# A change to a kernel

A Trainium2 kernel in Tile. Each change is traced through the code before it is run; then its result is given, and at the end why.

## The inputs

From the reference program:

~~~python
D_MODEL = 1024
BATCH = 1
SEQ = 512
DEPTH = 2
GRID_W = 64
CTX_LEN = 256
HEAD_DIM = 64
N_Q_HEADS = 8
N_KV_HEADS = 2
ATTN_WIDTH = N_Q_HEADS * HEAD_DIM
KV_WIDTH = 2 * N_KV_HEADS * HEAD_DIM
CONV_CH = D_MODEL - ATTN_WIDTH
CONF_K = 31
ROPE_AXIS_DIM = HEAD_DIM // 2
ROPE_THETA = 10000.0
Q_BLOCK = 128
EVEN_IN = ATTN_WIDTH + KV_WIDTH + 2 * CONV_CH
SC_K = 3
N_EXPERTS = 16
EC_CAPACITY = 2
EXPERT_FF = 1024
N_MOD = 6
EPS = 1e-6
N_EVEN = (DEPTH + 1) // 2
N_ODD = DEPTH // 2
kernel_name = "hybrid_attn_conformer_shortconv_ec_moe_dit"
_drawn_inputs = setup_inputs
def setup_inputs(seed: int = 0) -> dict:
    key = jax.random.key(seed)
    ks = iter(jax.random.split(key, 32))
    def nrm(shape, s):
        return jax.random.normal(next(ks), shape, jnp.float32) * s
    def gain(shape):
        return 1.0 + nrm(shape, 0.1)
    L, D, E, F = DEPTH, D_MODEL, N_EXPERTS, EXPERT_FF
    return {
        "x": nrm((BATCH, SEQ, D), 1.0),
        "c": nrm((BATCH, D), 1.0),
        "ctx": nrm((BATCH, CTX_LEN, D), 1.0),
        "c_ctx": nrm((D,), 1.0),
        "ada_w": nrm((L, D, N_MOD * D), 0.5 * D ** -0.5),
        "ada_b": nrm((L, N_MOD * D), 0.1),
        "norm1_g": gain((L, D)),
        "norm2_g": gain((L, D)),
        "ev_w_in": nrm((N_EVEN, D, EVEN_IN), D ** -0.5),
        "ev_q_g": gain((N_EVEN, HEAD_DIM)),
        "ev_k_g": gain((N_EVEN, HEAD_DIM)),
        "ev_conv_w": nrm((N_EVEN, CONF_K, CONV_CH), CONF_K ** -0.5),
        "ev_conv_b": nrm((N_EVEN, CONV_CH), 0.02),
        "ev_ln_g": gain((N_EVEN, CONV_CH)),
        "ev_ln_b": nrm((N_EVEN, CONV_CH), 0.02),
        "ev_w_out": nrm((N_EVEN, ATTN_WIDTH + CONV_CH, D), (ATTN_WIDTH + CONV_CH) ** -0.5),
        "sc_w_in": nrm((N_ODD, D, 3 * D), D ** -0.5),
        "sc_conv_w": nrm((N_ODD, SC_K, D), SC_K ** -0.5),
        "sc_w_out": nrm((N_ODD, D, D), D ** -0.5),
        "moe_w_r": nrm((L, D, E), D ** -0.5),
        "moe_w_gate": nrm((L, E, D, F), D ** -0.5),
        "moe_w_up": nrm((L, E, D, F), D ** -0.5),
        "moe_w_down": nrm((L, E, F, D), F ** -0.5),
        "final_g": gain((D,)),
    }
def setup_inputs(seed=0):
    import zlib
    import numpy as np
    out = dict(_drawn_inputs(seed))
    spreads = {}
    factors = {'ctx': 5.438,
     'ev_q_g': 8.0,
     'ev_k_g': 8.0,
     'ev_conv_b': 8.0,
     'ev_ln_g': 2.944,
     'ev_ln_b': 8.0}
    for name, (base, spread) in spreads.items():
        noise = np.random.default_rng([zlib.crc32(name.encode()), seed]).standard_normal(out[name].shape)
        drawn = base * np.exp(spread * noise) if base else spread * noise
        out[name] = jnp.asarray(drawn.astype(out[name].dtype))
    for name, factor in factors.items():
        out[name] = (out[name] * factor).astype(out[name].dtype)
    return out
~~~

## The kernel

This version passes the check below. Parts that the changes do not touch are left out, as marked.

~~~python
from contextlib import ExitStack
import concourse.bass as bass
import concourse.tile as tile
from concourse import mybir
from concourse.masks import make_identity
from concourse._compat import with_exitstack
F32 = mybir.dt.float32
F32R = mybir.dt.float32r
I32 = mybir.dt.int32
U32 = mybir.dt.uint32
AF = mybir.ActivationFunctionType
OP = mybir.AluOpType
AX = mybir.AxisListType
D = 1024
S = 512
KD = D // 128
NT = S // 128
NCTX = 2
NE = 16
EPS = 1e-6
TAPS = 31
PADW = 544
@with_exitstack
def backbone(ctx, tc, x, c, cx, c_ctx, ada_w, ada_b, norm1_g, norm2_g, ev_w_in, ev_q_g, ev_k_g,
             ev_conv_w, ev_conv_b, ev_ln_g, ev_ln_b, ev_w_out, sc_w_in, sc_conv_w, sc_w_out,
             moe_w_r, moe_w_gate, moe_w_up, moe_w_down, final_g, rope_cos, rope_sin, out):
    nc = tc.nc
    pe, act, dve, pool = nc.tensor, nc.scalar, nc.vector, nc.gpsimd
    ctx.enter_context(tc.manual_schedule())
    keep = ctx.enter_context(tc.tile_pool(name="keep", bufs=1))
    ringp = ctx.enter_context(tc.tile_pool(name="ringp", bufs=4))
    bigp = ctx.enter_context(tc.tile_pool(name="bigp", bufs=9))
    wp = ctx.enter_context(tc.tile_pool(name="wp", bufs=3))
    tp = ctx.enter_context(tc.tile_pool(name="tp", bufs=7))
    cp = ctx.enter_context(tc.tile_pool(name="cp", bufs=6))
    pp = ctx.enter_context(tc.tile_pool(name="pp", bufs=6))
    sp = ctx.enter_context(tc.tile_pool(name="sp", bufs=4))
    psum = ctx.enter_context(tc.tile_pool(name="psum", bufs=1, space=bass.MemoryType.PSUM))
    cnt = [0]
    def nm(p):
        cnt[0] += 1
        return f"{p}{cnt[0]}"
    def T(shape, dt=F32):
        return tp.tile(shape, dt, tag="t", name=nm("t"))
    def BIG(shape, dt=F32):
        return bigp.tile(shape, dt, tag="big", name=nm("big"))
    def W(shape, dt=F32):
        return wp.tile(shape, dt, tag="w", name=nm("w"))
    def P3(shape, dt=F32):
        return pp.tile(shape, dt, tag="p", name=nm("p"))
    def C4(shape, dt=F32):
        return cp.tile(shape, dt, tag="c", name=nm("c"))
    def RING(shape):
        return ringp.tile(shape, F32, tag="ring", name=nm("ring"))
    slots = [0]
    def SLOT(shape):
        slots[0] += 1
        i = (slots[0] - 1) % 14
        return RING(shape) if i < 4 else W(shape) if i < 7 else BIG(shape)
    def PA(shape):
        return psum.tile(shape, F32, tag="pa", name=nm("pa"), bufs=2)
    def PB(shape):
        return psum.tile(shape, F32, tag="pb", name=nm("pb"), bufs=4)
    def SM(shape, dt=F32, tag="sm", bufs=24):
        return sp.tile(shape, dt, tag=tag, name=nm("sm"), bufs=bufs)
    def K(shape, name, dt=F32):
        return keep.tile(shape, dt, tag=name, name=name)
    def bcast_rows(src, n):
        return bass.AP(tensor=src.tensor, offset=src.offset, ap=[[0, 128], [1, n]])
    hall = K([128, NT, D], "hall")
    h = [hall[:, t] for t in range(NT)]
    for t in range(NT):
        nc.sync.dma_start(h[t], x[0, t * 128:(t + 1) * 128, :])
    va = T([128, 128])
    act.dma_start(va[0:96], ada_b.rearrange("l (j p) -> (l j) p", p=128))
    act.dma_start(va[96:112], norm1_g.rearrange("l (j p) -> (l j) p", p=128))
# ... lines 77 to 86 left out
    qkg = K([128, 128], "qkg")
    pool.dma_start(qkg[:, 0:64], bcast_rows(ev_q_g, 64))
    pool.dma_start(qkg[:, 64:128], bcast_rows(ev_k_g, 64))
    cst = K([128, 2, NT, 32], "cst")
    pool.dma_start(cst[:, 0], rope_cos.rearrange("(t p) f -> p t f", p=128))
    pool.dma_start(cst[:, 1], rope_sin.rearrange("(t p) f -> p t f", p=128))
    wr = K([128, 2, KD, NE], "wr")
    for l in range(2):
        pool.dma_start(wr[:, l], moe_w_r[l].rearrange("(k p) e -> p k e", p=128))
    wra = K([128, KD, 32], "wra")
    pool.memset(wra, 0.0)
    ident = K([128, 128], "ident")
    make_identity(nc, ident)
    ones = K([128, 128], "ones")
    dve.memset(ones, 1.0)
    G5 = K([128, D], "G5")
    iota = K([128, S], "iota")
    pool.iota(iota, pattern=[[1, S]], base=0, channel_multiplier=0, allow_small_or_imprecise_dtypes=True)
    def vec_T(src, n, name):
        p = PB([128, 128])
        pe.transpose(p[:, 0:n], src[0:n, :], ident[0:n, 0:n])
        dst = K([128, n], name)
        dve.tensor_copy(dst, p[:, 0:n])
        return dst
# ... lines 111 to 118 left out
    def ada_finish(l, r, ps):
        st = T([128, 4, 128])
        act.copy(st, ps.rearrange("p (a b) -> p a b", b=128))
        pt = PB([128, 4, 4, 32])
        for cb in range(4):
            pe.transpose(pt[:, cb], st[:, cb, :], ident)
        for b in range(2 if l == 0 and r == 0 else 1):
            dve.tensor_tensor(
                mT[l][b][:, r * 16:(r + 1) * 16].rearrange("p (g a) -> p a g", a=4),
                pt[:, :, :, b],
                vaT[:, l * 48 + r * 16:l * 48 + (r + 1) * 16].rearrange("p (g a) -> p a g", a=4),
                op=OP.add)
    def ada_chunk(l, r, k):
        w = RING([128, 2048])
        nc.sync.dma_start(w, ada_w[l, k * 128:(k + 1) * 128, r * 2048:(r + 1) * 2048])
        return w
    def ada_vec_steps(l, rounds):
        for r in rounds:
            acc = [C4([128, 512]) for _ in range(4)]
            for k in range(KD):
                w = ada_chunk(l, r, k)
                for g in range(4):
                    wg = w[:, g * 512:(g + 1) * 512]
                    if k == 0:
                        dve.tensor_scalar(acc[g], wg, csil[:, k, 0:1], None, op0=OP.mult)
                    else:
                        dve.scalar_tensor_tensor(acc[g], wg, csil[:, k, 0:1], acc[g], op0=OP.mult, op1=OP.add)
                yield
            yield
            ps = PB([128, 512])
            for g in range(4):
                pe.matmul(ps[32 * g:32 * g + 32, :], ones[:, 0:32], acc[g], start=True, stop=True,
                          tile_position=(0, 32 * g))
            ada_finish(l, r, ps)
    def ada_steps(jobs, ahead):
        ws = {}
        ps = None
        for i, (l, r, k) in enumerate(jobs):
            for n in range(i, min(i + ahead + 1, len(jobs))):
                if n not in ws:
                    ws[n] = ada_chunk(*jobs[n])
            w = ws.pop(i)
            if k == 0:
                ps = PB([128, 512])
            for g in range(4):
                pe.matmul(ps[32 * g:32 * g + 32, :], csil[:, k, :], w[:, g * 512:(g + 1) * 512],
                          start=(k == 0), stop=(k == KD - 1), tile_position=(0, 32 * g))
            if k == KD - 1:
                ada_finish(l, r, ps)
            yield
    def mod_scale(l, b, g0, s0, name):
        a = K([128, KD], name)
        dve.scalar_tensor_tensor(a, mT[l][b][:, s0 * 8:s0 * 8 + 8], 1.0, vaT[:, g0:g0 + 8],
                                 op0=OP.add, op1=OP.mult)
        return a
    def row_bcast(col, dst):
        for half in range(2):
            p = PB([128, 4, 128])
            for j in range(4):
                dg = T([128, 128])
                dve.tensor_scalar(dg, ident, col[:, half * 4 + j:half * 4 + j + 1], None, op0=OP.mult)
                pe.matmul(p[:, j], ones, dg, start=True, stop=True)
            act.copy(dst[half], p.rearrange("p a b -> p (a b)"))
    def gate_rows(l):
        G2 = [C4([128, 512]) for _ in range(2)]
        row_bcast(mT[l][0][:, 16:24], G2)
        return G2
    def router_setup(l):
        a2 = mod_scale(l, 0, 112 + l * 8, 4, f"a2_{l}")
        sh2 = mT[l][0][:, 24:32]
        for k in range(KD):
            pool.tensor_scalar(wra[:, k, 0:NE], wr[:, l, k], a2[:, k:k + 1], None, op0=OP.mult)
        pc = PB([128, NE])
        for k in range(KD):
            pe.matmul(pc, sh2[:, k:k + 1].to_broadcast([128, 128]), wr[:, l, k], start=(k == 0), stop=(k == KD - 1))
        cb = SM([128, NE])
        dve.tensor_copy(cb, pc)
        return a2, sh2, cb
    def newton(v, ss, inv, n):
        dve.tensor_scalar(v, ss, inv, EPS, op0=OP.mult, op1=OP.add)
        ii = SM([128, n], I32, tag=f"nt{n}", bufs=4)
        dve.tensor_scalar(ii, v.bitcast(I32), 1, None, op0=OP.logical_shift_right)
        y = SM([128, n], tag=f"nt{n}", bufs=4)
        dve.tensor_scalar(y.bitcast(I32), ii, -1.0, float(0x5F3759DF), op0=OP.mult, op1=OP.add)
        dve.tensor_scalar(v, v, -0.5, None, op0=OP.mult)
        t = SM([128, n], tag=f"nt{n}", bufs=4)
        for _ in range(3):
            dve.tensor_tensor(t, y, y, op=OP.mult)
            dve.tensor_tensor(t, t, v, op=OP.mult)
            dve.scalar_tensor_tensor(y, t, 1.5, y, op0=OP.add, op1=OP.mult)
        return y
    def rms_rstd(tiles):
        n = len(tiles)
        ss = SM([128, n])
        for i, a in enumerate(tiles):
            junk = PA([128, D])
            act.activation(junk, a, AF.Square, accum_out=ss[:, i:i + 1])
        v = SM([128, n], tag=f"nt{n}", bufs=4)
        return newton(v, ss, 1.0 / D, n)
    def normalise(tiles, dst):
        rstd = rms_rstd(tiles)
        for i, a in enumerate(tiles):
            dve.tensor_scalar(dst[i], a, rstd[:, i:i + 1], None, op0=OP.mult)
    def split(hi, lo, src):
        act.copy(hi, src)
        pool.tensor_tensor(lo, src, hi.bitcast(F32), op=OP.subtract)
    def norm_T(xr, n, a, sh, hi, lo, hook=None, ks=range(KD), lag=2):
        w = n * 128
        for k in ks:
# ... lines 228 to 236 left out
        if hook:
            for k in range(KD - lag, KD):
                hook(k)
    def mm3(o, terms, first=True, last=True):
        n = len(terms)
        for i, (ah, al, bh, bl) in enumerate(terms):
            pe.matmul(o, ah, bh, start=first and i == 0, stop=False)
            pe.matmul(o, ah, bl, start=False, stop=False)
            pe.matmul(o, al, bh, start=False, stop=last and i == n - 1)
    def load_piece(src, c0, slot=None):
        w = (slot or RING)([128, KD, 256])
        nc.sync.dma_start(w, src[:, c0:c0 + 256].rearrange("(k p) n -> p k n", p=128))
        return w
    def split_cols(w, j):
        hl = W([128, 2, KD, 128], F32R)
        split(hl[:, 0], hl[:, 1], w[:, :, j * 128:(j + 1) * 128])
        return hl[:, 0], hl[:, 1]
    def split_rows(w, kh):
        hl = W([128, 2, 4, 256], F32R)
        split(hl[:, 0], hl[:, 1], w[:, kh * 4:(kh + 1) * 4, :])
        return hl[:, 0], hl[:, 1]
    def run_units(units, ahead=2, done=None):
        done = done or {}
        for i in range(min(ahead, len(units))):
            if i not in done:
                done[i] = units[i][0]()
        for i, (_, run) in enumerate(units):
            if i + ahead < len(units):
                done[i + ahead] = units[i + ahead][0]()
            run(done.pop(i))
    def chan_mm(p, w, Hh, Hl, mid=None):
        for kh in range(2):
            mm3(p, [(w[0][:, k], w[1][:, k], Hh[k], Hl[k]) for k in range(kh * 4, kh * 4 + 4)],
                first=(kh == 0), last=(kh == 1))
            if kh == 0 and mid:
                mid()
    def tok_mm(p, w, kh, Zh, Zl, n, mid=None):
        for t in range(n):
            ts_ = slice(t * 128, (t + 1) * 128)
            mm3(p[:, t], [(Zh[kh * 4 + k][:, ts_], Zl[kh * 4 + k][:, ts_], w[0][:, k], w[1][:, k])
                          for k in range(4)], first=(kh == 0 and t % 2 == 0), last=(kh == 1 and t % 2 == 1))
# ... lines 278 to 280 left out
    for _ in ada_steps([(0, 0, k) for k in range(KD)], 0):
        pass
    adas = ada_steps([(0, r, k) for r in (1, 2) for k in range(KD)] + [(1, 0, k) for k in range(KD)], 2)
    def fill(n):
        for _ in range(n):
            next(adas, None)
# ... lines 287 to 294 left out
    hnh = [BIG([128, 4, S], F32R) for _ in range(2)]
    hnl = [BIG([128, 4, S], F32R) for _ in range(2)]
    Hh = [hnh[k // 4][:, k % 4] for k in range(KD)]
    Hl = [hnl[k // 4][:, k % 4] for k in range(KD)]
    raws = {"u0": pu0, "g0": pg0}
    first = {}
    def first_mm(p, w):
        def f(k):
            mm3(p, [(w[0][:, k], w[1][:, k], Hh[k], Hl[k])], first=(k == 0), last=(k == KD - 1))
        return f
# ... lines 305 to 309 left out
    def conv_steps():
        for j in range(4):
            while gpads[j] is None:
                yield
            pair = [C4([128, S]), C4([128, S])]
            gp = gpads[j]
            accs[j] = pair[0]
            dve.tensor_scalar(pair[0], gp[:, 0:S], vcT[:, j:j + 1], vbT[:, j:j + 1], op0=OP.mult, op1=OP.add)
            dve.tensor_scalar(pair[1], gp[:, 1:1 + S], vcT[:, 4 + j:5 + j], None, op0=OP.mult)
            yield
            for k in range(2, TAPS):
                acc = pair[k % 2]
                dve.scalar_tensor_tensor(acc, gp[:, k:k + S], vcT[:, k * 4 + j:k * 4 + j + 1], acc,
                                         op0=OP.mult, op1=OP.add)
                yield
            dve.tensor_tensor(pair[0], pair[0], pair[1], op=OP.add)
            yield
    conv = conv_steps()
    def taps(n):
        for _ in range(n):
            next(conv, None)
    qt = BIG([128, NT, 512])
    kvt = BIG([128, NT + NCTX, 256])
    ck = {}
    def need(name, c0):
        def f():
            raws[name] = load_piece(win, c0)
        return f
    def glu_units(j):
        def run_u(w):
            if j == 0:
                ck["u"] = first_p
                return
            ck["u"] = PB([128, S])
            chan_mm(ck["u"], w, Hh, Hl)
        def run_g(w):
            psg = PB([128, S])
            chan_mm(psg, w, Hh, Hl)
            sg = T([128, S])
            act.activation(sg, psg, AF.Sigmoid)
            gp = gpads[j] = C4([128, PADW])
            pool.memset(gp[:, 0:15], 0.0)
            pool.memset(gp[:, 15 + S:PADW], 0.0)
            dve.tensor_tensor(gp[:, 15:15 + S], ck["u"], sg, op=OP.mult)
        return [(lambda: split_cols(raws[f"u{j // 2}"], j % 2), run_u),
                (lambda: split_cols(raws[f"g{j // 2}"], j % 2), run_g)]
    def ctx_prep():
        xc = BIG([128, 2, D])
        xc1 = [xc[:, t] for t in range(NCTX)]
        normalise(hch, xc1)
        ck["h"] = BIG([128, KD, 256], F32R)
        ck["l"] = BIG([128, KD, 256], F32R)
        def flip_ctx(k):
            norm_T(xc1, NCTX, ac, mT[0][1][:, 0:8], lambda k: ck["h"][:, k], lambda k: ck["l"][:, k], ks=[k])
        return [lambda k=k: flip_ctx(k) for k in range(KD)]
    def kv_unit(kh):
        def run(w):
            if kh == 0:
                ck["p"] = PA([128, NT, 256])
                ck["c"] = PA([128, NCTX, 256])
            tok_mm(ck["p"], w, kh, Hh, Hl, NT)
            tok_mm(ck["c"], w, kh, [ck["h"][:, k] for k in range(KD)], [ck["l"][:, k] for k in range(KD)], NCTX)
            if kh == 1:
                act.copy(kvt[:, 0:NT], ck["p"])
                act.copy(kvt[:, NT:NT + NCTX], ck["c"])
        return (lambda: split_rows(raws["kv"], kh), run)
    def q_unit(i, kh):
        def run(w):
            if kh == 0:
                ck["p"] = PA([128, NT, 256])
            tok_mm(ck["p"], w, kh, Hh, Hl, NT)
            if kh == 1:
                act.copy(qt[:, :, i * 256:(i + 1) * 256], ck["p"])
        return (lambda: split_rows(raws[f"q{i}"], kh), run)
    rs = {}
    def head_rstd(tag, srcs, nhead):
        n = len(srcs) * nhead
        ss = SM([128, n], tag=f"ss{tag}", bufs=1)
        for t, a in enumerate(srcs):
            sq = T([128, nhead, 64])
            act.activation(sq, a.rearrange("p (a b) -> p a b", b=64), AF.Square)
            dve.tensor_reduce(ss[:, t * nhead:(t + 1) * nhead], sq, axis=AX.X, op=OP.add)
        vv = SM([128, n], tag=f"nt{tag}", bufs=1)
        rs[tag] = SM([128, n], tag=f"rs{tag}", bufs=1)
        dve.tensor_copy(rs[tag], newton(vv, ss, 1.0 / 64, n))
    def k_stats():
        head_rstd("k", [kvt[:, t, 0:128] for t in range(NT + NCTX)], 2)
    def q_stats(half):
        head_rstd(f"q{half}", [qt[:, t, half * 256:(half + 1) * 256] for t in range(NT)], 4)
    tabs = []
    def rope_tables():
        for i in range(2):
            tb = G5[:, i * 512:(i + 1) * 512].rearrange("p (a b c) -> p a b c", a=4, b=NT)
            g1 = qkg[:, i * 64:i * 64 + 32]
            g2 = qkg[:, i * 64 + 32:i * 64 + 64]
            for n_, (cs, g) in enumerate(((0, g1), (1, g2), (0, g2), (1, g1))):
                pool.tensor_tensor(tb[:, n_], cst[:, cs], g[:, None, :].to_broadcast([128, NT, 32]), op=OP.mult)
            tabs.append(tb)
    def rope(x1, x2, tb, u, d1, d2):
        pool.tensor_tensor(u[0], x1, tb[0], op=OP.mult)
        pool.tensor_tensor(u[1], x2, tb[1], op=OP.mult)
        pool.tensor_tensor(u[2], x2, tb[2], op=OP.mult)
        pool.tensor_tensor(u[3], x1, tb[3], op=OP.mult)
        pool.tensor_tensor(d1, u[0], u[1], op=OP.subtract)
        pool.tensor_tensor(d2, u[2], u[3], op=OP.add)
    KT = [BIG([128, 2, NT * 128 + NCTX * 128], F32R) for _ in range(2)]
    QT = [BIG([128, 4, S], F32R) for _ in range(2)]
    NK = NT + NCTX
    def k_prep():
        kn = P3([128, NK, 2, 64])
        dve.tensor_tensor(kn, kvt[:, :, 0:128].rearrange("p t (a b) -> p t a b", b=64),
                          rs["k"].rearrange("p (t a) -> p t a", a=2)[:, :, :, None].to_broadcast([128, NK, 2, 64]),
                          op=OP.mult)
        kr = P3([128, NK, 2, 64])
        dve.tensor_tensor(kr[:, NT:].rearrange("p t a b -> p (t a) b"), kn[:, NT:].rearrange("p t a b -> p (t a) b"),
                          qkg[:, 64:128][:, None, :].to_broadcast([128, 2 * NCTX, 64]), op=OP.mult)
        for a in range(2):
            u = T([128, 4, NT, 32])
            rope(kn[:, 0:NT, a, 0:32], kn[:, 0:NT, a, 32:64], [tabs[1][:, i] for i in range(4)],
                 [u[:, i] for i in range(4)], kr[:, 0:NT, a, 0:32], kr[:, 0:NT, a, 32:64])
        def halves_k(t):
            k2 = T([128, 2, 2, 2, 64], F32R)
            src = kr[:, t][:, :, None, :].to_broadcast([128, 2, 2, 64])
            dve.tensor_copy(k2[:, :, 0], src)
            dve.tensor_tensor(k2[:, :, 1], src, k2[:, :, 0].bitcast(F32), op=OP.subtract)
            return lambda: flip_k(t, k2)
        def flip_k(t, k2):
            p = PB([128, 2, 2, 128])
            for kv in range(2):
                for i in range(2):
                    pe.transpose(p[:, kv, i], k2[:, kv, i].bitcast(F32).rearrange("p a b -> p (a b)"), ident)
            for kv in range(2):
                act.copy(KT[kv][:, :, t * 128:(t + 1) * 128], p[:, kv])
        return [lambda t=t: halves_k(t) for t in range(NK)]
    def q_prep(t, half):
        hs = slice(half * 4, half * 4 + 4)
        qq = P3([128, 2, 4, 64])
        qn, qr = qq[:, 0], qq[:, 1]
        dve.tensor_tensor(qn, qt[:, t].rearrange("p (a b) -> p a b", b=64)[:, hs],
                          rs[f"q{half}"][:, t * 4:t * 4 + 4][:, :, None].to_broadcast([128, 4, 64]), op=OP.mult)
        u = T([128, 4, 4, 32])
        rope(qn[:, :, 0:32], qn[:, :, 32:64], [tabs[0][:, i, t][:, None, :].to_broadcast([128, 4, 32]) for i in range(4)],
             [u[:, i] for i in range(4)], qr[:, :, 0:32], qr[:, :, 32:64])
        def halves_q():
            q2 = T([128, 4, 2, 64], F32R)
            dve.tensor_copy(q2[:, :, 0], qr)
            dve.tensor_tensor(q2[:, :, 1], qr, q2[:, :, 0].bitcast(F32), op=OP.subtract)
            return lambda: flip_q(q2)
        def flip_q(q2):
            p = PB([128, 4, 128])
            for i in range(4):
                pe.transpose(p[:, i], q2[:, i].bitcast(F32).rearrange("p a b -> p (a b)"), ident)
            act.copy(QT[half][:, :, t * 128:(t + 1) * 128], p)
        return halves_q
    units = (glu_units(0) + glu_units(1) + [kv_unit(0), kv_unit(1), q_unit(0, 0), q_unit(0, 1)] + glu_units(2)
             + [q_unit(1, 0), q_unit(1, 1)] + glu_units(3))
    later = []
    def advance(limit=None):
        todo = later[:limit]
        del later[:len(todo)]
        new = []
        for f in todo:
            g = f()
            if g:
                new += g if isinstance(g, list) else [g]
        later.extend(new)
    hooks = {0: [need("kv", 512), ctx_prep], 1: [need("q0", 0), rope_tables], 3: [need("u1", 1024)],
             4: [need("g1", 1536)], 5: [k_stats, k_prep], 6: [need("q1", 256)],
             7: [lambda: q_stats(0), lambda: q_prep(0, 0), lambda: q_prep(1, 0)],
             8: [lambda: q_prep(2, 0), lambda: q_prep(3, 0)],
             11: [lambda: q_stats(1)], 12: [lambda: q_prep(0, 1), lambda: q_prep(1, 1)]}
    def wrap(i, u):
        def run(w):
            fill(1)
            u[1](w)
            advance(4)
            for f in hooks.get(i, []):
                g = f()
                if g:
                    later.extend(g if isinstance(g, list) else [g])
            taps(9 if i < 12 else 5)
        return (u[0], run)
    run_units([wrap(i, u) for i, u in enumerate(units)], done=first)
    mh = BIG([128, 4, S], F32R)
    ml = BIG([128, 4, S], F32R)
    gh = BIG([128, 4, S], F32R)
    gl = BIG([128, 4, S], F32R)
    def ln_steps():
        pm = PB([128, S])
        for j in range(4):
            pe.matmul(pm, ones, accs[j], start=(j == 0), stop=(j == 3))
        yield
        pv = None
        for j in range(4):
            dve.scalar_tensor_tensor(accs[j], pm, -1.0 / S, accs[j], op0=OP.mult, op1=OP.add)
            if j % 2:
                yield
        pv = PB([128, S])
        for j in range(4):
            sq = T([128, S])
            act.activation(sq, accs[j], AF.Square)
            pe.matmul(pv, ones, sq, start=(j == 0), stop=(j == 3))
            if j % 2:
                yield
        vv, yy, t2 = (T([128, S]) for _ in range(3))
        dve.tensor_scalar(vv, pv, 1.0 / S, EPS, op0=OP.mult, op1=OP.add)
        dve.tensor_scalar(t2.bitcast(I32), vv.bitcast(I32), 1, None, op0=OP.logical_shift_right)
        yield
        dve.tensor_scalar(yy.bitcast(I32), t2.bitcast(I32), -1.0, float(0x5F3759DF), op0=OP.mult, op1=OP.add)
        dve.tensor_scalar(vv, vv, -0.5, None, op0=OP.mult)
        yield
        for _ in range(3):
            dve.tensor_tensor(t2, yy, yy, op=OP.mult)
            yield
            dve.tensor_tensor(t2, t2, vv, op=OP.mult)
            dve.scalar_tensor_tensor(yy, t2, 1.5, yy, op0=OP.add, op1=OP.mult)
            yield
        for j in range(4):
            dve.tensor_tensor(accs[j], accs[j], yy, op=OP.mult)
            yield
        yield "tail"
        for j in range(4):
            act.activation(accs[j], accs[j], AF.Silu, scale=vbT[:, 4 + j:5 + j], bias=vbT[:, 8 + j:9 + j])
            act.copy(gh[:, j], accs[j])
            dve.tensor_tensor(gl[:, j], accs[j], gh[:, j].bitcast(F32), op=OP.subtract)
    ln = ln_steps()
    steps = [(pr, t, hh) for pr in range(4) for t in range(NT) for hh in (2 * pr, 2 * pr + 1)]
    st = {}
    sums = {}
    def score(i):
        pr, t, hh = steps[i]
        ts_ = slice(t * 128, (t + 1) * 128)
        if i % 8 == 0:
            sums[pr] = SM([128, 8], tag="sums", bufs=2)
        s_ = PA([128, 2, 512])
        sf = s_.rearrange("p a b -> p (a b)")[:, 0:NK * 128]
        for b0, b1 in ((0, 512), (512, NK * 128)):
            for n_ in range(2):
                pe.matmul(sf[:, b0:b1], QT[hh // 4][:, hh % 4, ts_], KT[pr // 2][:, n_, b0:b1],
                          start=(n_ == 0), stop=(n_ == 1))
        st_ = SM([128, 2], bufs=8, tag="soft")
        dve.tensor_reduce(st_[:, 0:1], sf, axis=AX.X, op=OP.max)
        dve.tensor_scalar(st_[:, 1:2], st_[:, 0:1], -0.125, None, op0=OP.mult)
        st[i] = (sf, st_)
    def expo(i):
        pr = steps[i][0]
        sf, st_ = st[i]
        p_ = P3([128, NK * 128])
        act.activation(p_, sf, AF.Exp, scale=0.125, bias=st_[:, 1:2], accum_out=sums[pr][:, i % 8:i % 8 + 1])
        st[i] = [p_, None]
    def flip(i):
        p_ = st[i][0]
        pt = P3([128, NK, 128])
        p1 = PB([128, 4, 128])
        for kt in range(4):
            pe.transpose(p1[:, kt], p_[:, kt * 128:(kt + 1) * 128], ident)
        act.copy(pt[:, 0:4], p1)
        p2 = PB([128, 2, 128])
        for kt in range(2):
            pe.transpose(p2[:, kt], p_[:, (4 + kt) * 128:(5 + kt) * 128], ident)
        act.copy(pt[:, 4:6], p2)
        st[i][1] = pt
    pos = {}
    def apply_v(i):
        pr, t, hh = steps[i]
        kv = pr // 2
        if t == 0:
            pos[pr] = PB([128, S])
        po = pos[pr]
        ts_ = slice(t * 128, (t + 1) * 128)
        for kt in range(NK):
            for n_ in range(2):
                pe.matmul(po[64 * n_:64 * n_ + 64, ts_], kvt[:, kt, 128 + kv * 64:192 + kv * 64],
                          st[i - 1 + n_][1][:, kt], start=(kt == 0), stop=(kt == NK - 1),
                          tile_position=(0, 64 * n_))
        if t == NT - 1:
            rinv = SM([128, 8], tag="rinv", bufs=2)
            dve.reciprocal(rinv, sums[pr])
            rw = T([128, NT, 2, 64])
            dve.tensor_copy(rw, rinv.rearrange("p (q a) -> p q a", a=2)[:, :, :, None].to_broadcast([128, NT, 2, 64]))
            rr = PB([128, S])
            for q in range(NT):
                pe.matmul(rr[:, q * 128:(q + 1) * 128], rw[:, q].rearrange("p a b -> p (a b)"), ident,
                          start=True, stop=True)
            rb = T([128, S])
            act.copy(rb, rr)
            o = T([128, S])
            dve.tensor_tensor(o, po, rb, op=OP.mult)
            act.copy(mh[:, pr], o)
            dve.tensor_tensor(ml[:, pr], o, mh[:, pr].bitcast(F32), op=OP.subtract)
    ns = len(steps)
    wout = {}
    score(0)
    score(1)
    fill(2)
    expo(0)
    tail = False
    for i in range(ns):
        if i + 1 < ns:
            expo(i + 1)
        if i + 2 < ns:
            score(i + 2)
        flip(i)
        if i and i % 2 == 0:
            apply_v(i - 1)
        advance(1)
        if i % 2 and i < 12:
            fill(1)
        if i in (3, 5):
            later.append(q_prep(i // 2 + 1, 1))
        if i < 14:
            taps(2)
        if i == 14:
            taps(124)
        if i >= 14 and not tail:
            tail = next(ln) == "tail"
        if i == 20:
            wout["G2"] = gate_rows(0)
        if i == 21:
            wout["r"] = router_setup(0)
        if i == 24:
            wout[0] = load_piece(ev_w_out[0], 0)
            wout[1] = load_piece(ev_w_out[0], 256)
            wout["s"] = {n_: split_rows(wout[n_], 0) for n_ in range(2)}
    apply_v(ns - 1)
    fill(48)
    for _ in ln:
        pass
    def out_proj(l, wout, zh, zl, ow, G2, before=(), done=None):
        ssp = SM([128, 4, NT], tag="ssp", bufs=1)
        pa = {}
        ps = {}
        def unit(i, kh):
            def prep():
                if i not in ow:
                    ow[i] = load_piece(wout, i * 256)
                return split_rows(ow[i], kh)
            def run(w):
                cs = slice(i * 256, (i + 1) * 256)
                if kh == 0:
                    pa[i] = PA([128, NT, 256])
                tok_mm(pa[i], w, kh, zh, zl, NT)
                for f, j in after.get((i, kh), ()):
                    f(j)
                if kh == 0:
                    return
                o = [T([128, 2, 256]) for _ in range(2)]
                for th in range(2):
                    dve.tensor_tensor(o[th], pa[i][:, 2 * th:2 * th + 2],
                                      G2()[i // 2][:, (i % 2) * 256:(i % 2) * 256 + 256][:, None, :].to_broadcast([128, 2, 256]), op=OP.mult)
                    dve.tensor_tensor(hall[:, 2 * th:2 * th + 2, cs], hall[:, 2 * th:2 * th + 2, cs], o[th],
                                      op=OP.add)
                    for t in (2 * th, 2 * th + 1):
                        act.activation(o[th][:, t % 2], h[t][:, cs], AF.Square, accum_out=ssp[:, i, t:t + 1])
            return prep, run
        hT = {}
        def logits_flip(i):
            for k in (2 * i, 2 * i + 1):
                p = PB([128, S])
                for t in range(NT):
                    pe.transpose(p[:, t * 128:(t + 1) * 128], h[t][:, k * 128:(k + 1) * 128], ident)
                hT[k] = T([128, S])
                (act.copy if k % 2 else dve.tensor_copy)(hT[k], p)
        def logits_mm(i):
            if i == 0:
                ps["l"] = PB([128, 128])
            pl = ps["l"]
            for k in (2 * i, 2 * i + 1):
                for t in range(NT):
                    pe.matmul(pl[32 * t:32 * t + 32, :], wra[:, k], hT[k][:, t * 128:(t + 1) * 128],
                              start=(k == 0), stop=(k == KD - 1), tile_position=(0, 32 * t))
        after = {(1, 1): [(logits_flip, 0)], (2, 0): [(logits_mm, 0), (logits_flip, 1)], (3, 0): [(logits_mm, 1)],
                 (3, 1): [(logits_flip, 2)]}
# ... lines 683 to 686 left out
        return ssp, ps["l"]
    zh = [mh[:, k] for k in range(4)] + [gh[:, k] for k in range(4)]
    zl = [ml[:, k] for k in range(4)] + [gl[:, k] for k in range(4)]
    route0 = out_proj(0, ev_w_out[0], zh, zl, {0: wout[0], 1: wout[1]}, lambda: wout["G2"],
                      done=wout["s"])
    def moe(l, setup, route):
        a2, sh2, cb = setup
        ssp, pl = route
        lg = T([128, 128])
        act.copy(lg, pl)
        pt = PB([128, NT, 32])
        pe.transpose(pt.rearrange("p a b -> p (a b)"), lg, ident)
        ss = SM([128, NT])
        dve.tensor_reduce(ss, ssp.rearrange("p a b -> p b a"), axis=AX.X, op=OP.add)
        rstd = newton(SM([128, NT], tag="nt4", bufs=4), ss, 1.0 / D, NT)
        lt = SM([128, NT, NE], tag="af", bufs=2)
        dve.tensor_tensor(lt, pt[:, :, 0:NE], rstd[:, :, None].to_broadcast([128, NT, NE]), op=OP.mult)
        dve.tensor_tensor(lt, lt, cb[:, None, :].to_broadcast([128, NT, NE]), op=OP.add)
        mx = SM([128, NT])
        dve.tensor_reduce(mx, lt, axis=AX.X, op=OP.max)
        af = SM([128, NT, NE], tag="af", bufs=2)
        dve.tensor_tensor(af, lt, mx[:, :, None].to_broadcast([128, NT, NE]), op=OP.subtract)
        act.activation(af, af, AF.Exp)
        sm = SM([128, NT])
        dve.tensor_reduce(sm, af, axis=AX.X, op=OP.add)
        rc = SM([128, NT])
        dve.reciprocal(rc, sm)
        dve.tensor_tensor(af, af, rc[:, :, None].to_broadcast([128, NT, NE]), op=OP.mult)
        pq = PB([128, S])
        for t in range(NT):
            pe.transpose(pq[0:NE, t * 128:(t + 1) * 128], af[:, t], ident)
        work = [T([128, S]) for _ in range(2)]
        dve.tensor_copy(work[0][0:NE], pq[0:NE])
        xr = [BIG([128, 2, D]) for _ in range(2)]
        xr2 = [xr[t // 2][:, t % 2] for t in range(NT)]
        for t in range(NT):
            act.activation(xr2[t], h[t], AF.Copy, scale=rstd[:, t:t + 1])
        gd = SM([128, 128], tag="gd", bufs=2)
        ix = SM([128, 64], U32, tag="ix", bufs=1)
        idd = SM([128, 128], tag="gd", bufs=2)
        for r in range(8):
            g8 = gd[0:NE, r * 8:(r + 1) * 8]
            src, dst = work[r % 2][0:NE], work[1 - r % 2][0:NE]
            dve.max(out=g8, in_=src)
            if r < 7:
                dve.match_replace(out=dst, in_to_replace=g8, in_values=src, imm_value=-1.0)
# ... lines 733 to 736 left out
        pg = PB([128, 2, NE])
        pe.transpose(pg[:, 0], gd[0:NE], ident[0:NE, 0:NE])
        pe.transpose(pg[:, 1], idd[0:NE], ident[0:NE, 0:NE])
        gateT = SM([128, NE], tag="gateT", bufs=1)
        dve.tensor_copy(gateT, pg[:, 0])
        isel = SM([128, NE // 2], tag="isel", bufs=1)
        pgi = pg[:, 1].rearrange("p (a b) -> p a b", b=2)
        dve.tensor_copy(isel[0:64], pgi[0:64, :, 0])
        dve.tensor_copy(isel[64:128], pgi[64:128, :, 1])
        def gather(pair):
            C = P3([128, S])
            dve.tensor_scalar(C, iota, isel[:, pair:pair + 1], None, op0=OP.is_equal)
            pp_ = PB([128, NT, 128])
            for t in range(NT):
                pe.transpose(pp_[:, t], C[:, t * 128:(t + 1) * 128], ident)
            Pm = T([128, NT, 128])
            act.copy(Pm, pp_)
            pa = PA([128, KD, 128])
            xs = [C4([128, 4, 128]) for _ in range(2)]
            def part(ks):
                for k in ks:
                    for t in range(NT):
                        pe.matmul(pa[:, k], xr2[t][:, k * 128:(k + 1) * 128], Pm[:, t],
                                  start=(t == 0), stop=(t == NT - 1))
                for k in ks:
                    dve.tensor_scalar(xs[k // 4][:, k % 4], pa[:, k], a2[:, k:k + 1], sh2[:, k:k + 1],
                                      op0=OP.mult, op1=OP.add)
            return C, xs, part
        def scatter(C, ys):
            for t in range(NT):
                for dh in range(2):
                    ds = slice(dh * 512, (dh + 1) * 512)
                    p = PB([128, 512])
                    pe.matmul(p, C[:, t * 128:(t + 1) * 128], ys[dh], start=True, stop=True)
                    dve.tensor_tensor(h[t][:, ds], h[t][:, ds], p, op=OP.add)
        def chunks(src, e):
            for kk in range(0, KD, 2):
                w = SLOT([128, 2, D])
                nc.sync.dma_start(w, src[l, e, kk * 128:(kk + 2) * 128, :].rearrange("(k p) n -> p k n", p=128))
                for k in (kk, kk + 1):
                    yield k, w[:, k - kk]
        def halves(ps, lhs, w, k):
            for f in range(2):
                pe.matmul(ps[64 * f:64 * f + 64, :], lhs, w[:, f * 512:(f + 1) * 512], start=(k == 0),
                          stop=(k == KD - 1), tile_position=(0, 64 * f))
# ... lines 782 to 846 left out
        def __init__(self, buf):
            self.buf = buf
        def __getitem__(self, k):
            return self.buf[k // 4][:, k % 4]
    zh, zl = Z(zhb), Z(zlb)
    def sc_unit(j, i):
        def prep():
            if j % 2 == 0 and j:
                praw[i] = load_piece(sc_w_in[0], (D, 2 * D, 0)[i] + (j // 2) * 256)
            return split_cols(praw[i], j % 2)
# ... lines 857 to 895 left out
    rstd = rms_rstd(h)
# ... lines 897 to 900 left out
_INS = ['x', 'c', 'ctx', 'c_ctx', 'ada_w', 'ada_b', 'norm1_g', 'norm2_g', 'ev_w_in', 'ev_q_g', 'ev_k_g',
        'ev_conv_w', 'ev_conv_b', 'ev_ln_g', 'ev_ln_b', 'ev_w_out', 'sc_w_in', 'sc_conv_w', 'sc_w_out',
        'moe_w_r', 'moe_w_gate', 'moe_w_up', 'moe_w_down', 'final_g', 'rope_cos', 'rope_sin']
_OUTS = [((1, 512, 1024), 'float32')]
def _rope_tables():
    import numpy as _np
    f = _np.float32
    pos = _np.arange(S)
    row, col = (pos // 64).astype(f), (pos % 64).astype(f)
    inv = _np.power(f(10000.0), -_np.arange(0, 32, 2).astype(f) / f(32)).astype(f)
    ang = _np.concatenate([row[:, None] * inv, col[:, None] * inv], axis=-1).astype(f)
    return _np.cos(ang).astype(f), _np.sin(ang).astype(f)
def kernel(**inputs):
# ... lines 914 to 921 left out
    arrays, args = {}, []
    for name in _INS:
        a = _np.ascontiguousarray(inputs[name])
        arrays[f"in_{name}_dram"] = a
        args.append(nc.dram_tensor(f"in_{name}_dram", a.shape, _mybir.dt.from_np(a.dtype), kind="ExternalInput").ap())
    for i, (shape, dtype) in enumerate(_OUTS):
        dt = _mybir.dt.from_np(_np.dtype(dtype))
        args.append(nc.dram_tensor(f"out_{i}_dram", shape, dt, kind="ExternalOutput").ap())
# ... lines 930 to 935 left out
~~~

## The check

Each version is built for the chip and then run in the instruction-level simulator with its race detector on. The run must end, and the outputs must be finite and agree with the reference within bounds. A version can fail by a data race, a semaphore race, a deadlock, NaN or inf, wrong values, a read of memory that it has not written, or a refusal by the build. The simulator fills memory that was never written with NaN and refuses most reads of bytes that still belong to an earlier tile. Tile gives a tile its slot at its first write; tiles of one tag take their slots in the order in which the code first writes them, while other ready work may be reordered; a deadlock over slots is found when the kernel is built.

## Change 1, to the kernel above

~~~diff
--- before.py
+++ after.py
@@ -31,9 +31,8 @@
     ringp = ctx.enter_context(tc.tile_pool(name="ringp", bufs=4))
     bigp = ctx.enter_context(tc.tile_pool(name="bigp", bufs=9))
     wp = ctx.enter_context(tc.tile_pool(name="wp", bufs=3))
-    tp = ctx.enter_context(tc.tile_pool(name="tp", bufs=7))
-    cp = ctx.enter_context(tc.tile_pool(name="cp", bufs=6))
-    pp = ctx.enter_context(tc.tile_pool(name="pp", bufs=6))
+    tp = ctx.enter_context(tc.tile_pool(name="tp", bufs=11))
+    pp = ctx.enter_context(tc.tile_pool(name="pp", bufs=5))
     sp = ctx.enter_context(tc.tile_pool(name="sp", bufs=4))
     psum = ctx.enter_context(tc.tile_pool(name="psum", bufs=1, space=bass.MemoryType.PSUM))
     cnt = [0]
@@ -49,7 +48,7 @@
     def P3(shape, dt=F32):
         return pp.tile(shape, dt, tag="p", name=nm("p"))
     def C4(shape, dt=F32):
-        return cp.tile(shape, dt, tag="c", name=nm("c"))
+        return tp.tile(shape, dt, tag="t", name=nm("t"))
     def RING(shape):
         return ringp.tile(shape, F32, tag="ring", name=nm("ring"))
     slots = [0]
@@ -412,7 +411,9 @@
         pool.tensor_tensor(u[3], x1, tb[3], op=OP.mult)
         pool.tensor_tensor(d1, u[0], u[1], op=OP.subtract)
         pool.tensor_tensor(d2, u[2], u[3], op=OP.add)
-    KT = [BIG([128, 2, NT * 128 + NCTX * 128], F32R) for _ in range(2)]
+    KA = BIG([128, 2, (NT + NCTX) * 128], F32R)
+    KB = BIG([128, 2, (NT + NCTX) * 128], F32R)
+    dve.tensor_copy(KB[64:96], ones[64:96, 0:1][:, :, None].to_broadcast([32, 2, (NT + NCTX) * 128]))
     QT = [BIG([128, 4, S], F32R) for _ in range(2)]
     NK = NT + NCTX
     def k_prep():
@@ -438,8 +439,8 @@
             for kv in range(2):
                 for i in range(2):
                     pe.transpose(p[:, kv, i], k2[:, kv, i].bitcast(F32).rearrange("p a b -> p (a b)"), ident)
-            for kv in range(2):
-                act.copy(KT[kv][:, :, t * 128:(t + 1) * 128], p[:, kv])
+            act.copy(KA[:, :, t * 128:(t + 1) * 128], p[:, :, 0])
+            act.copy(KB[0:64, :, t * 128:(t + 1) * 128], p[0:64, :, 1])
         return [lambda t=t: halves_k(t) for t in range(NK)]
     def q_prep(t, half):
         hs = slice(half * 4, half * 4 + 4)
@@ -504,26 +505,22 @@
             dve.scalar_tensor_tensor(accs[j], pm, -1.0 / S, accs[j], op0=OP.mult, op1=OP.add)
             if j % 2:
                 yield
-        pv = PB([128, S])
+        pv = PB([128, NT])
         for j in range(4):
             sq = T([128, S])
             act.activation(sq, accs[j], AF.Square)
-            pe.matmul(pv, ones, sq, start=(j == 0), stop=(j == 3))
-            if j % 2:
-                yield
-        vv, yy, t2 = (T([128, S]) for _ in range(3))
-        dve.tensor_scalar(vv, pv, 1.0 / S, EPS, op0=OP.mult, op1=OP.add)
-        dve.tensor_scalar(t2.bitcast(I32), vv.bitcast(I32), 1, None, op0=OP.logical_shift_right)
+            for t in range(NT):
+                pe.matmul(pv[:, t:t + 1], sq[:, t * 128:(t + 1) * 128], ones[:, 0:1], start=(j == 0 and t == 0),
+                          stop=(j == 3 and t == 3))
+            yield
+        rstd = newton(SM([128, NT], tag="nt4", bufs=4), pv, 1.0 / S, NT)
         yield
-        dve.tensor_scalar(yy.bitcast(I32), t2.bitcast(I32), -1.0, float(0x5F3759DF), op0=OP.mult, op1=OP.add)
-        dve.tensor_scalar(vv, vv, -0.5, None, op0=OP.mult)
+        yy = PB([128, S])
+        for t in range(NT):
+            dg = T([128, 128])
+            dve.tensor_scalar(dg, ident, rstd[:, t:t + 1], None, op0=OP.mult)
+            pe.matmul(yy[:, t * 128:(t + 1) * 128], ones, dg, start=True, stop=True)
         yield
-        for _ in range(3):
-            dve.tensor_tensor(t2, yy, yy, op=OP.mult)
-            yield
-            dve.tensor_tensor(t2, t2, vv, op=OP.mult)
-            dve.scalar_tensor_tensor(yy, t2, 1.5, yy, op0=OP.add, op1=OP.mult)
-            yield
         for j in range(4):
             dve.tensor_tensor(accs[j], accs[j], yy, op=OP.mult)
             yield
@@ -533,105 +530,120 @@
             act.copy(gh[:, j], accs[j])
             dve.tensor_tensor(gl[:, j], accs[j], gh[:, j].bitcast(F32), op=OP.subtract)
     ln = ln_steps()
-    steps = [(pr, t, hh) for pr in range(4) for t in range(NT) for hh in (2 * pr, 2 * pr + 1)]
-    st = {}
-    sums = {}
-    def score(i):
-        pr, t, hh = steps[i]
+    NP = 4
+    mm = [K([128, NT, 32], f"mm{i}") for i in range(2)]
+    for m_ in mm:
+        pool.memset(m_, 0.0)
+    msk = K([128, 2], "msk")
+    pool.memset(msk, 0.0)
+    pool.memset(msk[64:68, 1:2], 1.0)
+    pool.memset(msk[64:66, 1:2], 0.0)
+    pool.memset(msk[64:66, 0:1], 1.0)
+    mx, sb, qb, pts, pos, acc = {}, {}, {}, {}, {}, {}
+    def score(pr, n_, t):
+        hh = 2 * pr + n_
+        g = hh // 4
         ts_ = slice(t * 128, (t + 1) * 128)
-        if i % 8 == 0:
-            sums[pr] = SM([128, 8], tag="sums", bufs=2)
-        s_ = PA([128, 2, 512])
-        sf = s_.rearrange("p a b -> p (a b)")[:, 0:NK * 128]
-        for b0, b1 in ((0, 512), (512, NK * 128)):
-            for n_ in range(2):
-                pe.matmul(sf[:, b0:b1], QT[hh // 4][:, hh % 4, ts_], KT[pr // 2][:, n_, b0:b1],
-                          start=(n_ == 0), stop=(n_ == 1))
-        st_ = SM([128, 2], bufs=8, tag="soft")
-        dve.tensor_reduce(st_[:, 0:1], sf, axis=AX.X, op=OP.max)
-        dve.tensor_scalar(st_[:, 1:2], st_[:, 0:1], -0.125, None, op0=OP.mult)
-        st[i] = (sf, st_)
-    def expo(i):
-        pr = steps[i][0]
-        sf, st_ = st[i]
-        p_ = P3([128, NK * 128])
-        act.activation(p_, sf, AF.Exp, scale=0.125, bias=st_[:, 1:2], accum_out=sums[pr][:, i % 8:i % 8 + 1])
-        st[i] = [p_, None]
-    def flip(i):
-        p_ = st[i][0]
-        pt = P3([128, NK, 128])
-        p1 = PB([128, 4, 128])
-        for kt in range(4):
-            pe.transpose(p1[:, kt], p_[:, kt * 128:(kt + 1) * 128], ident)
-        act.copy(pt[:, 0:4], p1)
-        p2 = PB([128, 2, 128])
-        for kt in range(2):
-            pe.transpose(p2[:, kt], p_[:, (4 + kt) * 128:(5 + kt) * 128], ident)
-        act.copy(pt[:, 4:6], p2)
-        st[i][1] = pt
-    pos = {}
-    def apply_v(i):
-        pr, t, hh = steps[i]
-        kv = pr // 2
+        if n_ == 0 and t == 0:
+            mx[pr] = SM([128, 2, 2, NT], bufs=2, tag="mx")
         if t == 0:
+            qb[hh] = T([128, S], F32R)
+            pool.tensor_copy(qb[hh][0:64], QT[g][0:64, hh % 4].bitcast(F32))
+        def mm2(o, ks_):
+            pe.matmul(o, QT[g][:, hh % 4, ts_], KA[:, g, ks_], start=True, stop=False)
+            pe.matmul(o, QT[g][0:64, hh % 4, ts_], KB[0:64, g, ks_], start=False, stop=True)
+        sa = PB([128, S])
+        mm2(sa, slice(0, S))
+        dve.tensor_reduce(mx[pr][:, n_, 0, t:t + 1], sa, axis=AX.X, op=OP.max)
+        if t % 2 == 0:
+            sb[hh] = PB([128, 2, 256])
+        mm2(sb[hh][:, t % 2], slice(S, NK * 128))
+        if t % 2:
+            dve.tensor_reduce(mx[pr][:, n_, 1, t - 1:t + 1], sb[hh], axis=AX.X, op=OP.max)
+    def max_rows(pr):
+        m_ = mm[pr % 2]
+        v = mx[pr]
+        dve.tensor_tensor(v[:, :, 0], v[:, :, 0], v[:, :, 1], op=OP.max)
+        hi = m_[:, :, 0:4].rearrange("p t (n w) -> p n w t", w=2)
+        dve.tensor_scalar(hi[:, :, 0].bitcast(F32R), v[:, :, 0], -1.0, None, op0=OP.mult)
+        dve.scalar_tensor_tensor(hi[:, :, 1].bitcast(F32R), v[:, :, 0], -1.0, hi[:, :, 0], op0=OP.mult,
+                                 op1=OP.subtract)
+        p = PB([128, S])
+        for t in range(NT):
+            pe.matmul(p[64:96, t * 128:(t + 1) * 128], m_[:, t], ident, start=True, stop=True, tile_position=(0, 64))
+        for n_ in range(2):
+            act.activation(qb[2 * pr + n_][64:96], p[64:96], AF.Copy, scale=msk[64:96, n_:n_ + 1])
+    def score_T(pr, kt):
+        g = pr // 2
+        ks_ = slice(kt * 128, (kt + 1) * 128)
+        p = PA([128, 2, S])
+        for n_ in range(2):
+            hh = 2 * pr + n_
+            pe.matmul(p[:, n_], KA[:, g, ks_], QT[g][:, hh % 4], start=True, stop=False)
+            pe.matmul(p[:, n_], KB[0:96, g, ks_], qb[hh][0:96], start=False, stop=True)
+        pts[pr, kt] = P3([128, 2, S])
+        act.activation(pts[pr, kt], p, AF.Exp, scale=0.125)
+    def apply_v(pr, kt):
+        g = pr // 2
+        if kt == 0:
             pos[pr] = PB([128, S])
+            acc[pr] = P3([128, 2, S])
         po = pos[pr]
-        ts_ = slice(t * 128, (t + 1) * 128)
-        for kt in range(NK):
-            for n_ in range(2):
-                pe.matmul(po[64 * n_:64 * n_ + 64, ts_], kvt[:, kt, 128 + kv * 64:192 + kv * 64],
-                          st[i - 1 + n_][1][:, kt], start=(kt == 0), stop=(kt == NK - 1),
-                          tile_position=(0, 64 * n_))
-        if t == NT - 1:
-            rinv = SM([128, 8], tag="rinv", bufs=2)
-            dve.reciprocal(rinv, sums[pr])
-            rw = T([128, NT, 2, 64])
-            dve.tensor_copy(rw, rinv.rearrange("p (q a) -> p q a", a=2)[:, :, :, None].to_broadcast([128, NT, 2, 64]))
-            rr = PB([128, S])
-            for q in range(NT):
-                pe.matmul(rr[:, q * 128:(q + 1) * 128], rw[:, q].rearrange("p a b -> p (a b)"), ident,
-                          start=True, stop=True)
-            rb = T([128, S])
-            act.copy(rb, rr)
-            o = T([128, S])
-            dve.tensor_tensor(o, po, rb, op=OP.mult)
-            act.copy(mh[:, pr], o)
-            dve.tensor_tensor(ml[:, pr], o, mh[:, pr].bitcast(F32), op=OP.subtract)
-    ns = len(steps)
+        pt = pts[pr, kt]
+        for n_ in range(2):
+            pe.matmul(po[64 * n_:64 * n_ + 64], kvt[:, kt, 128 + g * 64:192 + g * 64], pt[:, n_],
+                      start=(kt == 0), stop=(kt == NK - 1), tile_position=(0, 64 * n_))
+        if kt:
+            pool.tensor_tensor(acc[pr], pts[pr, 0] if kt == 1 else acc[pr], pt, op=OP.add)
+    def attn_out(pr):
+        rr = PB([128, S])
+        for n_ in range(2):
+            pe.matmul(rr[64 * n_:64 * n_ + 64], ones[:, 0:64], acc[pr][:, n_], start=True, stop=True,
+                      tile_position=(0, 64 * n_))
+        rb = T([128, S])
+        dve.reciprocal(rb, rr)
+        o = T([128, S])
+        dve.tensor_tensor(o, pos[pr], rb, op=OP.mult)
+        act.copy(mh[:, pr], o)
+        dve.tensor_tensor(ml[:, pr], o, mh[:, pr].bitcast(F32), op=OP.subtract)
+    NM = NP * NK
     wout = {}
-    score(0)
-    score(1)
-    fill(2)
-    expo(0)
-    tail = False
-    for i in range(ns):
-        if i + 1 < ns:
-            expo(i + 1)
-        if i + 2 < ns:
-            score(i + 2)
-        flip(i)
-        if i and i % 2 == 0:
-            apply_v(i - 1)
-        advance(1)
-        if i % 2 and i < 12:
+    plan = {}
+    def at(m, f, *args):
+        plan.setdefault(m, []).append((f, args))
+    for pr in range(NP):
+        for i, o_ in enumerate((-8, -7, -7, -6, -5, -5, -4, -3)):
+            at(pr * NK + o_, score, pr, i // 4, i % 4)
+        at(pr * NK - 2, max_rows, pr)
+        at(pr * NK + NK + 1, attn_out, pr)
+    def woven(m):
+        advance(2)
+        if m < 11:
+            taps(2)
             fill(1)
-        if i in (3, 5):
-            later.append(q_prep(i // 2 + 1, 1))
-        if i < 14:
-            taps(2)
-        if i == 14:
+        if m in (2, 4):
+            later.append(q_prep(m // 2 + 1, 1))
+        if m == 11:
             taps(124)
-        if i >= 14 and not tail:
-            tail = next(ln) == "tail"
-        if i == 20:
+        if m >= 11 and "tail" not in wout:
+            if next(ln) == "tail":
+                wout["tail"] = True
+        if m == 15:
             wout["G2"] = gate_rows(0)
-        if i == 21:
+        if m == 16:
             wout["r"] = router_setup(0)
-        if i == 24:
+        if m == 18:
             wout[0] = load_piece(ev_w_out[0], 0)
             wout[1] = load_piece(ev_w_out[0], 256)
             wout["s"] = {n_: split_rows(wout[n_], 0) for n_ in range(2)}
-    apply_v(ns - 1)
+    for m in range(-8, NM + 2):
+        if -1 <= m < NM - 1:
+            score_T((m + 1) // NK, (m + 1) % NK)
+        for f, args in plan.get(m, ()):
+            f(*args)
+        if 0 <= m < NM:
+            apply_v(m // NK, m % NK)
+            woven(m)
     fill(48)
     for _ in ln:
         pass
~~~

### Trace

1. The hunks, in order.
- Pools: `cp` is removed, tag "t" goes from 7 to 11 slots, tag "p" from 6 to 5.
- `C4` now allocates on tag "t".
- `KT` becomes `KA` and `KB` on tag "big"; a new `dve.tensor_copy(KB[64:96], ...)` writes ones.
- `flip_k` writes `KA` (hi of both kv heads) and `KB[0:64]` (lo).
- `ln_steps`: `pv` becomes [128, 4], `rstd` comes from `newton` on tag "nt4", `yy` is a "pb" tile.
- Attention is rewritten: new `mm`, `msk`, `mx`, `qb` (tag "t"), `pts` and `acc` (tag "p", [128, 2, 512]), and a schedule over m = -8..25.

2. SBUF space, per partition. Before: "t" 7 × 2048, "c" 6 × 2176 (`gp` [128, 544]), "p" 6 × 3072, in all 14336 + 13056 + 18432 = 45824 B. After: "t" 11 × 2176 = 23936, "p" 5 × 4096 = 20480, in all 44416. Added: `mm` 2 × 512, `msk` and `mx` under 200 B. Tag "nt4" already has 4 slots. The total comes to about 45600 B, no growth, as far as the printed tiles size the tags.

3. The early write of `KB`. Does it wait for a "big" slot that only later work frees? Tag "big" has 9 slots, given at first write. `fill(n)` is followed by lines 287 to 294, left out; `hch` and `pu0` are defined in unprinted lines. Printed order of first writes after the change: `KB`, beside `hnh` ×2 and `hnl` ×2 (5), then `xc` (6), `ck["h"]`, `ck["l"]` (8). `xc` is last read by the eight `flip_ctx` calls, run by `advance(4)` in units 1 and 2. `kvt` at unit 5 makes 8 live; `ck` h and l are released after unit 5 (6). `KA`, `qt`, `QT[0]` bring it to 9. `QT[1]` is first written after hook 12, and `hnh`/`hnl` are last read by matmuls in unit 13. The count before the change was the same at that point (two `KT` tiles), so the printed lines show no new shortage.

4. Does every byte read from `KA`, `KB` and `qb` have a writer? `KA[:, :, t-cols]` gets `p[:, :, 0]` for t = 0..5. `KB[0:64]` gets `p[0:64, :, 1]`, `KB[64:96]` the ones; reads are `KB[0:64]` and `KB[0:96]`. `qb[hh][0:64]` is written in `score` at t = 0, `qb[hh][64:96]` in `max_rows` at m = 6pr − 2, before `score_T(pr, 0)` at m = 6pr − 1. All covered.

5. Is `QT[1]` written before it is read? `score(2, 0, t)` runs at m = 4, 5, 5, 6. `q_prep(2, 1)` is queued at m = 2, halves at m = 3, flip at m = 4 in `woven`; t = 2 is read at m = 5. `q_prep(3, 1)` is queued at m = 4, halves at m = 5, flip in `woven(6)`. But `score(2, 0, 3)` stands in `plan[6]`, which runs before `woven(6)`.

6. Recount of step 5 from the code. `woven(m)` calls `advance(2)` first and appends after. `q_prep(2, 1)` runs at m = 2 and returns `halves_q`. `advance` at m = 3 runs `halves_q` and queues the lambda; `advance` at m = 4 runs `flip_q`, whose `act.copy(QT[half][:, :, t * 128:(t + 1) * 128], p)` writes columns 256..383. For t = 3: `q_prep` at m = 4, `halves_q` at m = 5, `flip_q` at m = 6, columns 384..511. The count holds.

7. The first read of `QT[1]`. `at(pr * NK + o_, score, pr, i // 4, i % 4)` with pr = 2, i = 0 gives m = 12 − 8 = 4. There hh = 4, g = 1, t = 0, so `pool.tensor_copy(qb[hh][0:64], QT[g][0:64, hh % 4].bitcast(F32))` runs. It reads all 512 columns of head slot 0. The loop body runs `plan.get(m, ())` before `woven(m)`. At m = 4 only `q_prep(0, 1)` and `q_prep(1, 1)` from hook 12 have been flipped (halves in unit 13, flips at m = 0). Columns 256..383 are written later in the same trip, columns 384..511 at m = 6. So the copy reads 256 columns on 64 partitions that no instruction has written under the name `QT[1]`. Tile orders the later `act.copy` behind this read, since it follows in the code. The slot was used by an earlier "big" tile: nine were live when `QT[1]` took its slot (step 3). These bytes still belong to that tile, and the simulator refuses such a read. The old code read only `QT[..][:, hh % 4, ts_]` from i = 16 on, long after the flips.

8. Does a slot deadlock at build come first? Tag "p", 5 slots. Trip m = −1: `pts[0,0]`; m = 0: `pts[0,1]`; `acc[0]` is first written at kt = 1. m = 1: `pts[0,2]`, then `acc[0]`: 4 live, and the add frees `pts[0,0]` and `pts[0,1]`. At the pair boundary: m = 5 `pts[1,0]`, m = 6 `pts[1,1]`, m = 7 `pts[1,2]` beside `acc[0]` makes 4; `attn_out(0)` at m = 7 frees `acc[0]` before `acc[1]`. `qq` from `q_prep` lives m = 2..3 and 4..5, adding one. The peak is within 5.

9. Tag "pb", 4 banks. `pos[0]` lives m = 0..7, `pos[1]` m = 6..13. At m = 6: `pos[0]`, `sb[4]` (written m = 5, t = 2), `sa`: 3; then `pos[1]`. At m = 7: two `pos`, then the plan order `attn_out(0)` (`rr`), `score(2, 1, 0)`, `score(2, 1, 1)`: `pos[0]` is freed first. `ps` of `ada_steps` lives over eight fills; 14 fills are spent in the units, so round (0, 2) ends at m = 1 and (1, 0) holds a bank over m = 2..9. At m = 6: `pos[0]`, `ps`, `sb[4]`, `sa` is 4; the last two are freed by reduces, then `pos[1]`, then the `flip_q` tile: 4. At m = 7 `rr` is the fourth. `pm` lives m = 11..13 with `pos[1]`, `pos[2]`: at m = 12 `sb[6]` from m = 11 is live with `pos[1]`, `pm`, `sa`: 4, freed before `pos[2]`. At m = 13 `rr` is the fourth. `yy` from m = 19 is read up to m = 23. Tight, with no fifth.

10. Tag "t", 11 slots. 123 tap steps are issued in the units (the first nine only yield), so at attention start `accs[0..2]`, the pair of j = 3 and `gp` are live: 6. `qb` adds up to 4 at m = 1..4 (`qb[0]`, `qb[1]`, `qb[2]`, `qb[3]`): 10. At m = 2 `u`, then `q2` at m = 3: 11 at most. At m = 4 `score_T(0, 5)` is the last reader of `qb[0]` and `qb[1]`, ahead of `qb[4]`. No cycle shows in the printed lines; users of "t" in `moe` and `sc_unit` are partly left out.

11. PSUM flags. `sb[hh][:, 1]` starts a group in the bank after half 0 has finished; the Trainium skill, PSUM — Partial Sum Buffer, states that the first matmul clears bits and leaves data, so half 0 survives. `pv` starts once, at j = 0, t = 0; columns 1..3 find cleared bits and overwrite, then accumulate. `po` halves lie in different quadrants. The GpSimd operands `qb`, `QT`, `acc`, `pts` are all in SBUF. `newton` takes `pv` as its single PSUM input.

12. Values. `p[64:68]` holds −max hi and lo for both heads, `msk` selects rows 64–65 or 66–67, and rows 68..95 are zero from the `mm` memset. `score_T` sums k_hi·(q_hi + q_lo) + k_lo·q_hi − max, which is sound.

13. Weighing. The slot counts close, narrowly, so the build is expected to finish. The read in step 7 is certain on every schedule, because it precedes its writers in the code. `score(2, 0, 3)` at m = 6 repeats the fault later. The forecast is a refused read of columns 256..511 of `QT[1]` at the `pool.tensor_copy` of trip m = 4; a slot deadlock or an operand refusal at build is the lesser possibility.

Verdict before the run: it reads memory that it has not written, or goes out of bounds (chance of passing: 3 in 100).

### Result

The version read memory that it had not written, or went out of bounds.

~~~text
RuntimeError: Attempt to read data for sbuf tensor big59_350 (id: 64) accessed memory that's potentially conflicting with
  - big34_242 (line 45, id: 48)
~~~

## Trying a fix

Step 7 found it. The reader `big59_350` (id 64) is likely `QT[1]`, all 512 columns of its head slot 0 copied at m = 4; `big34_242` (id 48) is likely the slot's previous owner, perhaps `hnl[0]`; line 45 is `BIG`'s return. Pair 2 must score after `woven(6)`, which also cures `score(2, 0, 3)`.

~~~diff
--- before.py
+++ after.py
@@ -613,5 +613,5 @@
         plan.setdefault(m, []).append((f, args))
     for pr in range(NP):
-        for i, o_ in enumerate((-8, -7, -7, -6, -5, -5, -4, -3)):
+        for i, o_ in enumerate((-5, -5, -5, -4, -4, -4, -3, -3) if pr == 2 else (-8, -7, -7, -6, -5, -5, -4, -3)):
             at(pr * NK + o_, score, pr, i // 4, i % 4)
         at(pr * NK - 2, max_rows, pr)
~~~

Pair 2 now scores at m = 7, 8 and 9, after all four flips of `QT[1]` and before `max_rows` at m = 10. Tag "t" holds fewer `qb` tiles at m = 4 to 6 and reaches at most 11 at m = 7. Tag "pb" peaks at 4 there, since `attn_out(0)` comes first in the plan and frees `pos[0]`. Left-out fills could shift these tight counts, so a slot deadlock or a hidden second fault remains possible. Chance of passing: 77 in 100.

The patched version passed the check.

The run confirms that scoring pair 2 at m = 7, 8 and 9 cures the fault, `score(2, 0, 3)`, now at m = 8, included, and that the slots of tags "t" and "pb" suffice; the patched version was not run on a chip. It does not confirm `hnl[0]`, a guess resting partly on left-out lines. Given up is the spread of these eight scores over six trips, from m = 4, now packed into three.

## Why change 1 failed

The rule comes from the check: in a reused slot, bytes not yet written under the new tile's name still belong to the slot's earlier tile, and most reads of them are refused, this `pool.tensor_copy` included. In the original kernel `score` read only the slice `ts_`, from `QT[1]` first at step 16, issued in trip 14, after the last flip in trip 7.

By the code, a chip would be harmed too (not run): stale columns in `qb[4]` enter head 4's k_lo·q_hi term, and its row maximum for tokens 384..511 comes from stale bytes.

The trace in hindsight. Step 7 decided it. Three counts are false. Step 7: "nine were live when `QT[1]` took its slot"; in code order five printed tiles were live at m = 0 (`KB`, `KA`, `kvt`, `qt`, `QT[0]`), as `hnh` and `hnl` ended in unit 13. The slot was still a reused one. Step 10: "123 tap steps"; the printed units issue 12 × 9 + 2 × 5 = 118, and the six tiles named are live. Step 10 also gives six as the count at attention start; the two `q2` tiles written in unit 13 stay live until the flips at m = 0, so it is eight, and eleven with `qb[0]`, `qb[1]` and `qb[2]` from m = −2, which still fits. Steps 3, 9 and 10 rested partly on left-out lines. The simulator ran, so the doubts over slots, space and operands at build are settled. The later fault that steps 5 and 13 name, `score(2, 0, 3)` at m = 6, is absent from the patched version.

To carry over. When a rewrite moves the first read of a tile earlier or widens it from a slice to the whole row, list the trip at which each deferred writer of that tile runs, including the order of calls within a trip. Confirm that every column read has its writer earlier in the code.
